# A change to a kernel

A Trainium2 kernel in raw Bass. Each change is traced through the code before it is run; then its result is given, and at the end why.

## The inputs

From the reference program:

~~~python
D_MODEL = 1024
BATCH = 1
SEQ = 512
DEPTH = 1
DEC_BATCH = 8
DEC_SEQ = 4
PAST_LEN = 1024
PAGE_SIZE = 128
D_MIX = D_MODEL
D_A = D_MIX // 4
G_A = 4
GD_A = D_A // G_A
CHUNK = 128
HEAD_DIM = 64
H_B = (D_MIX - D_A) // HEAD_DIM
D_B = H_B * HEAD_DIM
D_IN = 2 * D_A + 3 * D_B
DILATED = ((128, 1), (512, 4), (2048, 16))
WIN_MAX = max(w for w, _ in DILATED)
QBLK = 128
ROT_DIM = HEAD_DIM // 4
ROPE_THETA = 500000.0
PEER_HEADS = 8
N_KEYS = 128
N_EXPERTS = N_KEYS * N_KEYS
D_KEY = 256
DK_HALF = D_KEY // 2
TOPK = 16
TOK_BLK = 256
EPS = 1e-6
NEG = -1e30
kernel_name = "hybrid_gmlp_dilated_peer_step"
_drawn_inputs = setup_inputs
def setup_inputs(seed: int = 0) -> dict:
    key = jax.random.key(seed)
    ks = jax.random.split(key, 20)
    buf = min(WIN_MAX, PAST_LEN)
    f32 = jnp.float32
    nrm = lambda k, shape, sc: jax.random.normal(k, shape, f32) * sc
    return {
        "x_prompt": nrm(ks[0], (BATCH, SEQ, D_MODEL), 1.0),
        "x_sample": nrm(ks[1], (DEC_BATCH, DEC_SEQ, D_MODEL), 1.0),
        "cache_k_win": nrm(ks[2], (DEPTH, DEC_BATCH, buf, H_B, HEAD_DIM), 1.0),
        "cache_v_win": nrm(ks[3], (DEPTH, DEC_BATCH, buf, H_B, HEAD_DIM), 1.0),
        "attn_norm": 1.0 + nrm(ks[4], (DEPTH, D_MODEL), 0.02),
        "w_in": nrm(ks[5], (DEPTH, D_MODEL, D_IN), D_MODEL ** -0.5),
        "ln_v_g": 1.0 + nrm(ks[6], (DEPTH, D_A), 0.02),
        "ln_v_b": nrm(ks[7], (DEPTH, D_A), 0.02),
        "w_s": nrm(ks[8], (DEPTH, G_A, CHUNK, CHUNK), CHUNK ** -0.5),
        "b_s": 1.0 + nrm(ks[9], (DEPTH, G_A, CHUNK), 0.1),
        "w_out": nrm(ks[10], (DEPTH, D_MIX, D_MODEL), D_MIX ** -0.5),
        "ffn_norm": 1.0 + nrm(ks[11], (DEPTH, D_MODEL), 0.02),
        "peer_w_q": nrm(ks[12], (DEPTH, D_MODEL, PEER_HEADS * D_KEY), D_MODEL ** -0.5),
        "peer_sub_keys": nrm(ks[13], (DEPTH, PEER_HEADS, 2, N_KEYS, DK_HALF), DK_HALF ** -0.5),
        "peer_u": nrm(ks[14], (DEPTH, N_EXPERTS, D_MODEL), D_MODEL ** -0.5),
        "peer_v": nrm(ks[15], (DEPTH, N_EXPERTS, D_MODEL), 0.25),
        "final_norm": 1.0 + nrm(ks[16], (D_MODEL,), 0.02),
    }
def setup_inputs(seed=0):
    import zlib
    import numpy as np
    out = dict(_drawn_inputs(seed))
    spreads = {}
    factors = {'attn_norm': 2.829,
     'ln_v_g': 19.484,
     'ln_v_b': 20.205,
     'ffn_norm': 9.695,
     'final_norm': 23.367}
    for name, (base, spread) in spreads.items():
        noise = np.random.default_rng([zlib.crc32(name.encode()), seed]).standard_normal(out[name].shape)
        drawn = base * np.exp(spread * noise) if base else spread * noise
        out[name] = __import__('jax').numpy.asarray(drawn.astype(out[name].dtype))
    for name, factor in factors.items():
        out[name] = (out[name] * factor).astype(out[name].dtype)
    return out
~~~

## The kernel

This version passes the check below. Parts that the changes do not touch are left out, as marked.

~~~python
import math
from contextlib import ExitStack
import numpy as np
import concourse.bass as bass
from concourse import mybir
from concourse.alu_op_type import AluOpType as ALU
ACT = mybir.ActivationFunctionType
AX = mybir.AxisListType
F32 = mybir.dt.float32
U32 = mybir.dt.uint32
P = 128
D = 1024
KD = D // P
SEQ = 512
NB, NS = 8, 4
NSAMP = NB * NS
PAST = 1024
DA, DB, NH, HD = 256, 768, 12, 64
GA = 4
PAIRS = NH // 2
TOK = SEQ + NSAMP
TILES = [(t * P, P) for t in range(SEQ // P)] + [(SEQ, NSAMP)]
NT = len(TILES)
SAMP = NT - 1
HALF = DB // 2
CHUNKS = [("uv", 0, 2 * DA)] + [(n, 2 * DA + i * DB + j * HALF, HALF)
# ... lines 27 to 30 left out
STRIDED = 128
NEAR = 512
CK = STRIDED + NEAR
NEWK = NSAMP
SROWS = NH * NS
SCOLS = CK + NEWK
# ... lines 37 to 39 left out
HEADS = 8
NKEYS = 128
TOPK = 16
SLOTS = HEADS * TOPK
UR, VR, XR = 6, 12, 6
DG = 4
RING = 3
GROUPS = P // NSAMP
LINKS = 12
# ... lines 49 to 58 stand in the diff
          ident_c, logc_c, smask_c, snew_c, rope_c, iota_c, tril_c, blockm_c,
          y_p, y_s, k_p, v_p, k_s, v_s, gv_s):
    ctx = ExitStack()
    with ctx:
        def sb(name, n, dt=F32):
            return ctx.enter_context(nc.sbuf_tensor(name, [P, n], dt))
        def sem(name):
            return ctx.enter_context(nc.semaphore(name))
        area_w = sb("area_w", 16384)
        area_r = sb("area_r", 14720)
        area_t = sb("area_t", KD * TOK)
        area_x = sb("area_x", NT * D)
        area_v = sb("area_v", 6400)
        area_c = sb("area_c", 3328)
        def cut(area, a, *dims):
            n = math.prod(dims)
            v = area[:, a:a + n]
            if len(dims) == 2:
                v = v.rearrange("p (a b) -> p a b", a=dims[0])
            if len(dims) == 3:
                v = v.rearrange("p (a b c) -> p a b c", a=dims[0], b=dims[1])
            return v
# ... lines 81 to 92 stand in the diff
        s_first = cut(area_w, RING * PIECE + D, HEADS, 2 * NKEYS)
        cand = cut(area_w, RING * PIECE + 3 * D, TOPK * TOPK)
        cand_left = cut(area_w, RING * PIECE + 3 * D + 256, TOPK * TOPK)
        hot = cut(area_w, RING * PIECE + 3 * D + 512, 2 * TOPK * TOPK).rearrange("p (c i j) -> p c i j", c=2, i=TOPK)
        qT = cut(area_r, 0, PAIRS, TOK)
        kT = cut(area_r, PAIRS * TOK, PAIRS, TOK)
        u_ring = [cut(area_r, 2 * PAIRS * TOK + s * D, D) for s in range(UR)]
        v_ring = [cut(area_r, s * D, D) for s in range(VR - UR)] + u_ring
        x_ring = ([cut(area_r, s * 2 * D, 2 * D) for s in range(XR // 2)]
                  + [cut(area_r, 2 * PAIRS * TOK + s * 2 * D, 2 * D) for s in range(XR // 2)])
        keys = cut(area_r, 2 * PAIRS * TOK + UR * D, 2 * HEADS * NKEYS)
        h_stage = u_ring
        xn_first = u_ring[UR - 1]
        featT = cut(area_t, 0, KD, TOK)
        x_tile = [x_first] + [cut(area_x, t * D, D) for t in range(1, NT)]
# ... lines 108 to 113 stand in the diff
        REST = TOK - P
        q_col_rest = [cut(area_x, c * REST, REST) for c in range(2)]
        score = [cut(area_x, s * SCOLS, SCOLS) for s in range(SR)]
        probT = [cut(area_x, SR * SCOLS + s * 512, 512) for s in range(2)]
        score_first = [cut(area_r, 2 * PAIRS * TOK + s * P, P) for s in range(SR)]
        probT_first = [cut(area_r, 2 * PAIRS * TOK + (SR + s) * P, P) for s in range(4)]
        probT_pair = [cut(area_r, 2 * PAIRS * TOK + (SR + 2 * s) * P, 2 * P) for s in range(2)]
        QB = PAIRS * CG
        q_blk = [cut(area_x, SR * SCOLS + 1024 + s * QB, QB) for s in range(2)]
        OROWS = (NCG - 1) * CG + GROWS
        o_stage = cut(area_x, SR * SCOLS + 1024 + 2 * QB, DB // NCG)
        v_tok = cut(area_v, 0, NT, DB)
        u_tok = cut(area_v, NT * DB, NT, DA)
        vn = cut(area_v, NT * (DB + DA), NT, DA)
        xn_tile = [xn_first] + [cut(area_v, (t - 1) * D, D) for t in range(1, NT)]
# ... lines 129 to 167 left out
        hid_two = sb("hid", 2 * SLOTS)
        hid = [hid_two[:, s * SLOTS:(s + 1) * SLOTS] for s in range(2)]
# ... lines 170 to 187 left out
        x_cur = wide(1, D)
# ... lines 189 to 191 left out
        w_in_sem = [sem(f"w_in{s}") for s in range(RING)]
# ... lines 193 to 201 left out
        proj_done, proj_read = sem("proj_done"), sem("proj_read")
# ... lines 203 to 210 left out
        out_done, x2_ready, squared2, xn_ready = sem("out_done"), sem("x2_ready"), sem("squared2"), sem("xn_ready")
        xn_turned, xnT_ready = sem("xn_turned"), sem("xnT_ready")
        qz, wz = sem("qz"), sem("wz")
        q_done, q_copied = [sem(f"q_done{c}") for c in range(2)], [sem(f"q_copied{c}") for c in range(2)]
        s_done, s_ready = sem("s_done"), sem("s_ready")
        tops_exped = sem("tops_exped")
        u_landed = [sem(f"u_landed{s}") for s in range(UR)]
# ... lines 218 to 220 left out
                                                                sem("col_ready"), sem("diag_ready"))
        head_exped, head_gated, summed_den = sem("head_exped"), sem("head_gated"), sem("summed_den")
# ... lines 223 to 228 stand in the diff
        eid_ready, eidx_ready, eid_samp_ready = sem("eid_ready"), sem("eidx_ready"), sem("eid_samp_ready")
        eid_turned, eidT_ready = sem("eid_turned"), sem("eidT_ready")
# ... lines 231 to 233 left out
        NC = len(CHUNKS)
        UNITS = [(c, 0) for c in range(NC)] + [(c, t) for c in range(NC) for t in range(1, NT)]
        QK = [(c, t) for c, t in UNITS if CHUNKS[c][0] in "qk"]
# ... lines 237 to 240 left out
        MIX_AT = {0: 4} | {t: NC + 14 + 2 * (t - 1) for t in range(1, NT)}
        STATS_AT = {0: 0} | {t: NC + t - 1 for t in range(1, NT)}
        APPLY_AT = {t: STATS_AT[t] + (2 if t == 0 else 5) for t in range(NT)}
        ROTATE_AT, TURN_AT = {}, {}
        for c in range(NC):
            if CHUNKS[c][0] in "qk":
                a = NC + c * (NT - 1)
                ROTATE_AT[a + SAMP - 2] = c
                TURN_AT[a + SAMP], TURN_AT[a + SAMP + 1] = [qk_at[c, t] for t in (1, 2)], [qk_at[c, t] for t in (3, SAMP)]
        def q_of(i):
# ... lines 251 to 260 stand in the diff
        for pr in range(PAIRS):
            GROUP.append([len(ATT), len(ATT) + 1])
            ATT += [(2 * pr, 0), (2 * pr + 1, 0)]
        NG0, NU0 = len(GROUP), len(ATT)
        n_pairs = PAIRS * (NT - 2)
        for i in range(n_pairs):
            pr, t = i // (NT - 2), 1 + i % (NT - 2)
            GROUP.append([len(ATT), len(ATT) + 1])
            ATT += [(2 * pr, t), (2 * pr + 1, t)]
            if i % 2 == 1 and i // 2 < NB:
                GROUP.append([len(ATT)])
                ATT.append(("s", i // 2))
        NG = len(GROUP)
        samp_at = {b: ATT.index(("s", b)) for b in range(NB)}
        samp_group = {b: GROUP.index([samp_at[b]]) for b in range(NB)}
# ... lines 276 to 286 left out
        U_OF = [SLOTS] * (NT - 1) + [SLOTS // GROUPS]
        U_END = [sum(U_OF[:t + 1]) for t in range(NT)]
        V_OF = [n for _, n in TILES]
# ... lines 290 to 293 left out
        def by_pe(i):
            return i - sum(d < i for d in BY_DVE)
        def tile_of(i):
            return next(t for t in range(NT) if i < U_END[t])
        N_ITER = NG - NG0 + 3
# ... lines 299 to 304 stand in the diff
            sample = ATT[GROUP[i][0]][0] == "s"
            before = i + 1 < NG and ATT[GROUP[i + 1][0]][0] == "s"
# ... lines 307 to 312 left out
        def job_part(j):
            i, p = HEADS + JOBS_AHEAD + j // TOPK, {3: 0, 8: 1, 13: 2}.get(j % TOPK)
            return (i, p) if p is not None and i < len(JOBS) else None
        def job_tokens(i):
            ts = JOBS[i][1]
            return TILES[ts[0]][0], sum(TILES[t][1] for t in ts)
# ... lines 319 to 336 left out
        def _(sp):
            def load_x(t):
                a, n = TILES[t]
# ... lines 340 to 346 stand in the diff
                sp.dma_start(w_o_half[i], w_out[:, i * KD // 2:(i + 1) * KD // 2, :]).then_inc(w_out_in[i], 16)
            def load_wq(dst, h, landed):
                sp.dma_start(dst, w_q[:, h]).then_inc(landed, 16)
            def store_k(i):
                c, t = KS[i]
                a, n = TILES[t]
                sp.wait_ge(roped, qk_at[c, t] + 1)
                dst, a = (k_p, a) if t < SAMP else (k_s, 0)
                j = CHUNKS[c][1] - 2 * DA - DB
                sp.dma_start(dst[a:a + n, j:j + HALF], k_stage[i][0:n, :]).then_inc(k_out, 16)
# ... lines 357 to 359 left out
            part = KD // 2 * CHUNKS[0][2]
            sp.dma_start(area_w[:, 0:part], w_in[:, 0:part]).then_inc(w_first_in, 16)
            sp.dma_start(area_w[:, part:2 * part], w_in[:, part:2 * part]).then_inc(w_in_sem[0], 16)
            for m in range(1, RING):
                load_w(m)
            for m in range(RING, NC):
                sp.wait_ge(proj_done, units_through(m - RING))
                load_w(m)
                if m == RING:
                    sp.dma_start(gain[:], gains[0:1, :].broadcast_to([P, D])).then_inc(gain_in, 16)
                for t in {3: (1,), 4: (2, 3), 5: (4,)}.get(m, ()):
                    load_x(t)
            sp.wait_ge(proj_done, units_through(4))
            load_w_o(0)
            sp.wait_ge(proj_done, units_through(5))
            load_w_o(1)
            sp.wait_ge(proj_done, units_through(6))
            for h in range(2):
                load_wq(wq_first[h], h, wq_in[h])
# ... lines 379 to 398 stand in the diff
                sp.dma_start(kc[b % 2], k_cache[b][:, 0:PAIRS * CK].rearrange("p (r n) -> p r n", r=PAIRS)).then_inc(kc_in[b % 2], 16)
            def load_vc(b):
                if b % 2 == 0:
                    sp.dma_start(vc_even, v_cache[b][:, 0:CK // P, :]).then_inc(vc_in[0], 16)
                else:
                    sp.dma_start(vc_odd[0], v_cache[b][:, 0:VC_SPLIT, :]).then_inc(vc_in[1], 16)
                    sp.dma_start(vc_odd[1], v_cache[b][:, VC_SPLIT:CK // P, :]).then_inc(vc_in[1], 16)
# ... lines 406 to 414 stand in the diff
            for t, (a, n) in enumerate(TILES):
# ... lines 416 to 423 left out
            for b in range(NB):
                sp.wait_ge(scored, samp_at[b] + 1)
                if b + 2 < NB:
                    load_kc(b + 2)
                elif b == NB - 2:
                    load_w_o_cols(0)
                else:
                    sp.wait_ge(route_link, HEADS * LINKS)
# ... lines 432 to 443 left out
            for i in range(HEADS + 3, len(JOBS)):
                sp.wait_ge(q_done[1], i - 2)
                load_wq(wq_ring[(i - HEADS) % 3], JOBS[i][0], wq_again[(i - HEADS) % 3])
            sp.wait_ge(xn_ready, NT)
            sp.dma_start(gain[:], gains[2:3, :].broadcast_to([P, D])).then_inc(gain_in, 16)
# ... lines 449 to 458 left out
        def _(pe):
# ... lines 460 to 499 left out
            def project(u):
                c, t = UNITS[u]
                a, n = TILES[t]
                w = CHUNKS[c][2]
                m = c if u < NC else NC + c
# ... lines 505 to 511 stand in the diff
                    if u >= 3:
# ... lines 513 to 519 stand in the diff
                    if grouped(t):
                        cols = DA if c == 0 else P
                        for g in range(w // cols):
                            mm = pe.matmul(out_half(u)[CG * g:CG * g + n, 0:cols], featT[:, k, a:a + n],
                                           w_now[:, k, g * cols:(g + 1) * cols], start=(k == 0), stop=(k == KD - 1))
                    else:
                        mm = pe.matmul(out_half(u)[0:n, 0:w], featT[:, k, a:a + n], w_now[:, k, 0:w],
                                       start=(k == 0), stop=(k == KD - 1))
                mm.then_inc(proj_done, 1)
# ... lines 529 to 645 left out
            def project_first(k):
# ... lines 647 to 651 left out
                for c in range(2):
                    mm = pe.matmul(half(2 + c), featT[:, k, 0:P], w_o_half[k // m][:, k % m, c * 512:(c + 1) * 512],
                                   start=(k == 0), stop=(k == KD - 1))
                    if k == KD - 1:
                        mm.then_inc(out_done, 1)
# ... lines 657 to 667 left out
            def project_out(t, c, tokens=0):
# ... lines 669 to 689 left out
                mm.then_inc(out_done, 1)
                weigh_first(tokens)
            made = [0]
            def weigh_first(n):
                for j in range(made[0], made[0] + n):
                    weigh(j)
                made[0] += n
# ... lines 697 to 711 left out
            def queries(i, tokens=0):
                for c in range(2):
                    half_queries(i, c, tokens)
            def half_queries(i, c, tokens=0):
                h = JOBS[i][0]
                a, n = job_tokens(i)
                w = wq_first[h] if i < HEADS else wq_ring[(i - HEADS) % 3]
# ... lines 719 to 724 left out
                for k in range(KD):
                    mm = pe.matmul(half(4 + c)[:, 0:n], w[:, k, c * P:(c + 1) * P], featT[:, k, a:a + n],
                                   start=(k == 0), stop=(k == KD - 1))
                    if k == KD - 1:
# ... lines 729 to 735 stand in the diff
                    pe.wait_ge(q_copied[c], i + 1)
                for t in ts:
                    a, n = TILES[t]
                    k = score_at[t, h]
                    if k >= 2:
                        pe.wait_ge(s_ready, k - 1)
                    for c in range(2):
                        col = q_col_first[c] if i < HEADS else q_col_rest[c][:, a - first:a - first + n]
# ... lines 744 to 750 stand in the diff
            def turn_weights():
                pe.wait_ge(w_ready, 1)
                turn(half(7)[:, 0:P], hid[0], P).then_inc(w_turned, 1)
# ... lines 754 to 789 left out
            pe.wait_ge(proj_read, NC)
# ... lines 791 to 823 left out
            pe.wait_ge(proj_read, len(UNITS))
# ... lines 825 to 834 left out
            for t in range(2, NT + 1):
# ... lines 836 to 839 left out
                weigh_first(4)
            pe.wait_ge(xnT_ready, 2 * NT)
            pe.wait_ge(x2_ready, 2 * NT)
# ... lines 843 to 849 stand in the diff
                if t > 1:
                    start_sum(t)
                else:
                    pe.wait_ge(acc_read, 1)
                for j in range(U_OF[t]):
                    if X_END[t - 1] + j not in BY_DVE:
                        add_slot(t, j)
                    if t == 1 and job_part(j):
# ... lines 858 to 860 left out
                        else:
                            key_scores(i)
# ... lines 863 to 866 left out
        def _(act):
            def copy(out, src, scale=1.0):
                return nc.scalar.activation(out, src, ACT.Copy, scale=scale)
# ... lines 870 to 877 left out
            def square(t):
                n = TILES[t][1]
                act.wait_ge(x_in[t], 16)
                nc.scalar.activation(h_stage[t][0:n, :], x_tile[t][0:n, :], ACT.Square,
                                     accum_out=ssq[0:n, t:t + 1]).then_inc(summed, 1)
# ... lines 883 to 891 left out
            def copy_qkT(i):
# ... lines 893 to 898 left out
                copy(dst[:, b:b + 3, a:a + n], src).then_inc(qkT_ready, 1)
            def read_projection(u):
# ... lines 901 to 903 left out
                act.wait_ge(proj_done, u + 1)
                ps = out_half(u)
                unit = rstd[:, 0:1] if t == 0 else 1.0
                if kind == "uv":
                    copy(u_tok[0:n, t, :], ps[0:n, 0:DA], unit)
                    raw = ps[CG:CG + n, 0:DA] if grouped(t) else ps[0:n, DA:2 * DA]
                    copy(vn[0:n, t, :], raw, unit).then_inc(proj_read, 1)
# ... lines 911 to 933 left out
            def copy_gT(t):
# ... lines 935 to 937 left out
                copy(featT[:, 0:2, a:a + n], src).then_inc(gT_ready, 1)
            def exps(u):
# ... lines 940 to 942 left out
                nc.scalar.activation(score_of(u)[0:r, 0:n], score_of(u)[0:r, 0:n], ACT.Exp, bias=st[0:r, 0:1],
                                     scale=-1.0, accum_out=st[0:r, 2:3]).then_inc(exped, 1)
            def copy_pT(u):
# ... lines 946 to 949 left out
                if ATT[u][0] != "s":
                    copy(prob_of(u)[:, 0:n], half(4 + u % 2)[:, 0:n]).then_inc(pT_ready, 1)
                else:
                    m = CK // P * SROWS
                    copy(prob_of(u)[:, 0:m], half(4 + u % 2)[:, 0:m])
                    copy(prob_of(u)[0:NEWK, m:m + SROWS], half(4 + u % 2)[0:NEWK, m:m + SROWS]).then_inc(pT_ready, 1)
# ... lines 956 to 985 left out
            def copy_pair(g):
# ... lines 987 to 989 left out
                copy(probT_pair[g % 2], half(4 + g % 2)[:, 0:2 * P]).then_inc(pT_ready, 2)
            def store_pair(g):
                act.wait_ge(pv_done, 2 * g + 2)
                copy(featT[:, 2 + g, 0:P], half(6 + g % 2)[:, 0:P]).then_inc(att_ready, 2)
# ... lines 994 to 1024 left out
            def square_x2(t):
# ... lines 1026 to 1029 left out
                nc.scalar.activation(xn_tile[t][0:n, :], x_tile[t][0:n, :], ACT.Square,
                                     accum_out=ssq[0:n, t:t + 1]).then_inc(summed, 1)
                root(t, summed, NT + t, squared2)
            def copy_xnT(t):
                a, n = TILES[t]
                for i in range(2):
                    act.wait_ge(xn_turned, 2 * t + i + 1)
                    src = half(6 + i).rearrange("p (k n) -> p k n", k=4)[:, :, 0:n]
                    copy(featT[:, 4 * i:4 * i + 4, a:a + n], src).then_inc(xnT_ready, 1)
# ... lines 1039 to 1041 left out
            def copy_half_q(i, c):
                n = job_tokens(i)[1]
                act.wait_ge(q_done[c], i + 1)
# ... lines 1045 to 1047 left out
                copy(dst, half(4 + c)[:, 0:n]).then_inc(q_copied[c], 1)
            def copy_s(i):
                h, ts = JOBS[i]
                for t in ts:
# ... lines 1052 to 1054 left out
                    copy(s_of(t, h), half(6 + k % 2)[0:TILES[t][1], 0:2 * NKEYS], scale).then_inc(s_ready, 1)
            def read_out(t):
                n = TILES[t][1]
                for c in range(2):
                    act.wait_ge(out_done, 2 * t + c + 1)
                    for g, (lo, hi) in enumerate(OUT_COLS if t == SAMP else ((0, 512),)):
                        ins = copy(x_tile[t][0:n, c * 512 + lo:c * 512 + hi], half(4 + c)[CG * g:CG * g + n, 0:hi - lo])
                    ins.then_inc(x2_ready, 1)
            def exp_tops(t):
                n = TILES[t][1]
                act.wait_ge(route_link, (t + 1) * HEADS * LINKS)
                nc.scalar.activation(tops[0:n], tops[0:n], ACT.Exp).then_inc(tops_exped, 1)
            def exp_head(k):
                h = k % HEADS
                act.wait_ge(route_link, (k + 1) * LINKS)
# ... lines 1070 to 1076 stand in the diff
                act.wait_ge(wz, GROUPS)
                for g in range(GROUPS):
                    ins = copy(wd[g][:, 0:D:CG + 1], half(7)[:, CG * g:CG * (g + 1)])
                ins.then_inc(wd_ready, 1)
            def weigh_slot(t, j):
# ... lines 1082 to 1085 left out
                nc.scalar.activation(bent[:, j:j + 1], hid[t % 2][:, j:j + 1], ACT.Gelu).then_inc(bent_ready, 1)
# ... lines 1087 to 1091 left out
                copy(w_col[:, j:j + 1], g, bent[:, j:j + 1]).then_inc(col_ready, 1)
# ... lines 1093 to 1097 left out
                copy(diag[by_pe(i) % DG][:, 0:TILES[t][1]], eye, w_col[:, j:j + 1]).then_inc(diag_ready, 1)
            def read_sum(t):
                n = TILES[t][1]
                if t == 0:
                    act.wait_ge(v_free, VR + V_OF[0])
# ... lines 1103 to 1105 left out
                copy(x_tile[t][0:n, :], acc[0:n].rearrange("p a b -> p (a b)")).then_inc(acc_read, 1)
            def square_y(t):
# ... lines 1108 to 1111 left out
                    act.wait_ge(x_free, by_pe(X_END[t]))
                nc.scalar.activation(y_junk[0:n, :], sum_of(t), ACT.Square, accum_out=ssq[0:n, t:t + 1]).then_inc(summed, 1)
# ... lines 1114 to 1119 stand in the diff
            act.wait_ge(h_ready, 1)
            for u in range(NC):
                if u == NC - 1:
                    load_table(ACT.Exp)
                read_projection(u)
                if u >= 2 and UNITS[u - 2] in qk_at:
                    copy_qkT(qk_at[UNITS[u - 2]])
                if u == 1:
                    root_ln(0)
                for t in SQUARE_AT.get(u, ()):
# ... lines 1130 to 1139 left out
            for h in range(1, HEADS):
# ... lines 1141 to 1143 left out
                else:
                    copy_s(h - 1)
# ... lines 1146 to 1151 stand in the diff
                    read_projection(u)
                for t in range(1, NT):
                    if u == STATS_AT[t] + 4:
# ... lines 1155 to 1160 stand in the diff
                copy(wd[g].rearrange("p (a b) -> p a b", a=KD), ident[:].unsqueeze(1).to_broadcast([P, KD, P]), 0.0).then_inc(wz, 1)
            act.wait_ge(qz, 2)
# ... lines 1163 to 1180 left out
            for i in range(HEADS + 1, HEADS + JOBS_AHEAD):
                copy_s(i - 1)
# ... lines 1183 to 1188 stand in the diff
            ins.then_inc(eye_ready, 1)
            for t in range(1, NT):
                for j in range(U_OF[t]):
                    if t == SAMP and j == 0:
                        act.wait_ge(eye_ready, 1)
                    weigh_slot(t, j)
                    if t == 1 and j >= 4 and job_part(j - 4) and job_part(j - 4)[1] < 2:
# ... lines 1196 to 1203 stand in the diff
                        exp_head(FIRST[t] + j // TOPK + 1)
                    if t == SAMP - 1 and j == SLOTS - TOPK + 4:
# ... lines 1206 to 1211 left out
        def _(dve):
# ... lines 1213 to 1227 left out
            def invert_first():
                dve.wait_ge(squared, 1)
                then(vec.reciprocal(rstd[:, 0:1], rms[:, 0:1]))
                vec.tensor_scalar(rstd_q, rstd[:, 0:1], HD ** -0.5, None, ALU.mult).then_inc(h_ready, 1)
            def set_x_first():
                dve.wait_ge(squared2, 1)
                scaled_norm(0, x_cur, x_tile[0]).then_inc(xn_ready, 1)
# ... lines 1235 to 1279 left out
            def gate_u(t):
# ... lines 1281 to 1287 left out
                vec.tensor_tensor(u3, u3, out, ALU.mult).then_inc(gated, 1)
# ... lines 1289 to 1305 left out
            def normalise(u):
# ... lines 1307 to 1313 left out
                vec.tensor_scalar(score_of(u)[0:r, 0:n], score_of(u)[0:r, 0:n], st[0:r, 3:4], None,
                                  ALU.mult).then_inc(normed, 1)
# ... lines 1316 to 1329 left out
            def add_x(t):
                n = TILES[t][1]
                for c in range(2):
                    dve.wait_ge(out_done, 2 * t + c + 1)
                    xh = x_tile[t][0:n, c * 512:(c + 1) * 512]
                    vec.tensor_tensor(xh, xh, half(2 + c)[0:n, :], ALU.add).then_inc(x2_ready, 1)
            def route(k):
                t, h = k // HEADS, k % HEADS
                n = TILES[t][1]
                def linked(j):
                    wait_apart(dve, route_link, k * LINKS + j)
# ... lines 1341 to 1408 left out
                if t == 0:
# ... lines 1410 to 1412 left out
                    vec.tensor_scalar(eid[0:n, h * TOPK:(h + 1) * TOPK], e, 2.0, None, ALU.mult).then_inc(eid_ready, 1)
                    vec.tensor_scalar(eidx[0:n, h * TOPK:(h + 1) * TOPK], e, 2.0, 1.0, ALU.mult, ALU.add).then_inc(eidx_ready, 1)
# ... lines 1415 to 1433 left out
            def finish_head(k):
                t, h = k // HEADS, k % HEADS
                d = den[:, k - HEADS:k - HEADS + 1]
                dve.wait_ge(head_exped, k - HEADS + 1)
                if k >= 2 * HEADS:
                    dve.wait_ge(col_ready, (k - 2 * HEADS + 1) * TOPK)
                vec.reciprocal(d, d).then_inc(summed_den, 1)
                wait_apart(dve, summed_den, k - HEADS + 1)
                vec.tensor_scalar(gate[:, h * TOPK:(h + 1) * TOPK], tops[:, h, :], d, None, ALU.mult).then_inc(head_gated, 1)
            def copy_eidT():
                dve.wait_ge(eid_turned, 1)
                vec.tensor_copy(eidT[:, 0:SLOTS], half(6)[:, 0:P]).then_inc(eidT_ready, 1)
            def sample_indices():
                dve.wait_ge(eid_samp_ready, HEADS)
                a = (SAMP % 2) * SLOTS
                ins = to_groups(eid[:, a:a + NSAMP], eid_samp)
                then(ins)
# ... lines 1451 to 1457 stand in the diff
                    ins = vec.tensor_copy(x_cur, xn_tile[t])
                else:
                    for g in range(GROUPS):
                        ins = vec.tensor_copy(x_cur[g * NSAMP:(g + 1) * NSAMP, :], xn_tile[t][0:NSAMP, :])
                then(ins)
            def routings(ks):
                for k in ks:
                    yield from route(k)
                    yield
            def go_on(links, n=HEADS * NT * LINKS):
                for _ in range(n):
                    if next(links, SLOTS) == SLOTS:
                        break
            made_dots = [0]
            def dots_to(end):
# ... lines 1473 to 1478 stand in the diff
                                             op0=ALU.mult, op1=ALU.add,
                                             accum_out=hid[0][:, i:i + 1]).then_inc(u_free, 1)
            def dot(t, j):
# ... lines 1482 to 1484 left out
                u = x_ring[s][:, 0:D]
                vec.tensor_tensor_reduce(out=u, in0=u, in1=x_cur, scale=1.0, scalar=0.0, op0=ALU.mult, op1=ALU.add,
                                         accum_out=hid[t % 2][:, j:j + 1]).then_inc(hid_ready, 1)
            def add_rows(i):
                s, k, x = x_slot(i), BY_DVE.index(i), x_tile[1]
# ... lines 1490 to 1492 left out
                vec.scalar_tensor_tensor(out=x, in0=x_ring[s][:, D:2 * D], scalar=w_col[:, i:i + 1], in1=x,
                                         op0=ALU.mult, op1=ALU.add).then_inc(x_added, 1)
            def weights():
                dve.wait_ge(gelu_done, 1)
                vec.tensor_tensor(hid[0], hid[0], gate[:], ALU.mult).then_inc(w_ready, 1)
            def finish_y(t):
# ... lines 1499 to 1503 left out
                vec.scalar_tensor_tensor(out=y, in0=sum_of(t), scalar=s, in1=gain[0:n, :],
                                         op0=ALU.mult, op1=ALU.mult).then_inc(y_ready, 1)
# ... lines 1506 to 1513 left out
            vec.tensor_tensor(w3, w3, tril.unsqueeze(1).to_broadcast([P, GA, P]), ALU.mult).then_inc(ws_ready, 1)
# ... lines 1515 to 1528 left out
            vec.tensor_tensor(
# ... lines 1530 to 1532 left out
                ALU.mult).then_inc(wsb_ready, 1)
# ... lines 1534 to 1539 left out
            dve.wait_ge(xn_ready, 1)
            go_on(route(0))
# ... lines 1542 to 1547 stand in the diff
                go_on(links, 1)
            go_on(links)
            for u in range(NC, len(UNITS)):
# ... lines 1551 to 1555 left out
                elif UNITS[u] in qk_at and UNITS[u][1] == SAMP:
                    rotate(qk_at[UNITS[u]], u)
# ... lines 1558 to 1575 left out
            def experts_between(i, j):
# ... lines 1577 to 1579 left out
                go_on(links[0], 1)
                if j == 1 and i - NG0 == TOPS_ATT:
                    go_on(links[0])
                    finish_gates(0)
                for _ in range(dots_in_group(i, j)):
                    dots_to(min(made_dots[0] + 1, SLOTS))
                    go_on(links[0], 1)
            attend(NG0, NG, experts_between)
            dots_to(SLOTS)
# ... lines 1589 to 1591 left out
            weights()
            for t in range(1, NT):
# ... lines 1594 to 1602 stand in the diff
                    ks = ROUTE_STEP.get(g, [])
                    links = routings(ks)
                    for i in range(TOPK):
                        dot(t, h * TOPK + i)
                        if X_END[t - 1] + h * TOPK + i - 2 in BY_DVE:
                            add_rows(h * TOPK + i - 2)
                        if i == 3 and HEADS + 2 <= g + 1 < HEADS * SAMP:
# ... lines 1610 to 1619 stand in the diff
                    if g == 30:
# ... lines 1621 to 1625 left out
        def _(pool):
            def const(dst, src, landed):
                nc.gpsimd.dma_start(dst, src).then_inc(landed, 16)
            pool.wait_ge(w_in_sem[0], 16)
# ... lines 1630 to 1648 left out
                    in_offset=bass.IndirectOffsetOnAxis(ap=where, axis=0)).then_inc(landed[s], 16)
            single = uv_tab.rearrange("e (two d) -> (e two) d", two=2)
# ... lines 1651 to 1657 stand in the diff
                    pool.wait_ge(eidT_ready, 1)
                pool.wait_ge(v_free, j + 1)
                tok = (j % GROUPS) * NSAMP + j // GROUPS
                gather(v_ring, j % VR, single, eidT[:, tok:tok + 1], v_landed)
            def gather_both(t, j):
# ... lines 1663 to 1665 left out
                if i < XR:
                    pool.wait_ge(v_free, V_OF[0] + 2 * i + 2)
                else:
                    if i - XR in BY_DVE:
                        pool.wait_ge(x_added, BY_DVE.index(i - XR) + 1)
                    else:
# ... lines 1672 to 1679 stand in the diff
                for j in range(U_OF[t]):
                    gather_both(t, j)
def counts_log(dist, reach):
    c = sum(((dist >= 0) & (dist <= w // d * d) & (dist % d == 0) & reach).astype(np.int64) for w, d in BRANCHES)
# ... lines 1684 to 1709 left out
def kernel(x_prompt, x_sample, cache_k_win, cache_v_win, attn_norm, w_in, ln_v_g, ln_v_b, w_s, b_s, w_out,
# ... lines 1711 to 1718 left out
    kc = f(cache_k_win)[0].reshape(NB, PAST, DB)[:, order].transpose(0, 2, 1).reshape(NB, PAIRS, P, PAST).transpose(0, 2, 1, 3)
# ... lines 1720 to 1746 left out
~~~

## The check

Each version is built for the chip and then run in the instruction-level simulator with its race detector on. The run must end, and the outputs must be finite and agree with the reference within bounds. A version can fail by a data race, a semaphore race, a deadlock, NaN or inf, wrong values, a read of memory that it has not written, or a refusal by the build. The simulator fills memory that was never written with NaN and refuses most reads of bytes that still belong to an earlier tile. The race detector takes semaphore waits and drains, with what follows from them, as order. Queue order serves between TensorE's matmuls and transposes, except in the row-tile case below; on another engine it does not order a compute instruction's write after an earlier compute instruction's read, whatever the distance. It also counts as data races, when nothing orders them, two engines on one PSUM bank and 32-partition quadrant, reads included; two matmuls from different row tiles of one tiling mode into one bank and quadrant; and two Pool instructions in which different Q7 cores both read or both write the same 16 partitions, the cores being counted from each operand's start partition. A wait on an engine's compute instruction covers its earlier compute instructions. Most reads of SBUF or PSUM bytes last written under another tensor's name are refused, padding included.

## Change 1, to the kernel above

~~~diff
--- before.py
+++ after.py
@@ -49,10 +49,11 @@
 STEPS = [HEADS] * (NT - 1) + [HEADS // GROUPS]
 FIRST = [sum(STEPS[:t]) for t in range(NT)]
 NSTEP = sum(STEPS)
-DOTS_FIRST, DOTS_PROJ = 16, 84
+DOTS_FIRST, DOTS_PROJ = 10, 78
+BY_POOL = [17, 23, 29, 35, 41, 47, 53, 59]
 ROUTE_PROJ = {1: 2, 7: 3, 13: 4, 20: 5}
 ROUTE_ATT = {1: 6, 7: 7}
-ROUTE_STEP = {8: [9, 10]} | {g: [g + 2] for g in range(9, 24)} | {g: [2 * g - 22, 2 * g - 21] for g in range(24, 31)}
+ROUTE_STEP = {g: [g + 2] for g in range(8, 24)} | {g: [2 * g - 22, 2 * g - 21] for g in range(24, 31)}
 TOPS_ATT = 16
 JOBS_AHEAD = 3
 def build(nc, x_p, x_s, k_cache, v_cache, gains, gain_cols, w_in, ln_gb, w_sT, b_sT, w_out, w_q, keysT, uv_tab,
@@ -81,12 +82,12 @@
         PIECE = KD * 512
         w_o_half = [cut(area_w, (1 + i) * PIECE, KD // 2, D) for i in range(2)]
         WQ = KD * 2 * P
-        wq_first = [cut(area_w, h * WQ, KD, 2 * P) for h in range(2 * RING)] + [cut(area_v, DB, KD, 2 * P), cut(area_x, 5 * HALF, KD, 2 * P)]
-        kc = [cut(area_w, (1 + s) * PIECE, PAIRS, CK) for s in range(2)]
+        wq_first = [cut(area_w, (((h // 2) % RING) * 2 + h % 2) * WQ, KD, 2 * P) for h in range(HEADS)]
+        kc = [cut(area_w, 2 * s * PIECE, PAIRS, CK) for s in range(2)]
         VC_SPLIT = 3
-        vc_even = cut(area_w, 0, CK // P, DB)
+        vc_even = cut(area_w, PIECE, CK // P, DB)
         vc_odd = [cut(area_v, NT * DB, VC_SPLIT, DB), cut(area_c, 1408, CK // P - VC_SPLIT, DB)]
-        w_o_cols = [cut(area_w, (1 - c) * PIECE, KD, 512) for c in range(2)]
+        w_o_cols = [cut(area_w, c * PIECE, KD, 512) for c in range(2)]
         wq_ring = [cut(area_w, 2 * PIECE + a, KD, 2 * P) for a in (0, WQ, 2 * WQ + D)]
         s_rest = cut(area_w, 0, NT - 1, HEADS, 2 * NKEYS)
         x_first = cut(area_w, RING * PIECE, D)
@@ -108,6 +109,7 @@
         SR = 4
         k_stage = [cut(area_x, (s if s < 2 else s + 3) * HALF, HALF) for s in range(2 * NT)]
         q_stage = [cut(area_x, s * HALF, HALF) for s in (2, 3, 4, 12, 9, 10, 11, 8)]
+        x_copy = cut(area_v, DB, D)
         rope_a, rope_b = [cut(area_v, NT * DB - 2 * 3 * 96 + s * 3 * 96, 3 * 96) for s in range(2)]
         q_stage_first = [cut(area_r, 2 * PAIRS * TOK + (UR - 1) * D + s * HALF, HALF) for s in range(2)]
         q_col_first = [cut(area_x, 2 * HALF + c * P, P) for c in range(2)]
@@ -223,6 +225,7 @@
         eye_ready, numbered = sem("eye_ready"), sem("numbered")
         x_added, rest_added = sem("x_added"), sem("rest_added")
         u_free, v_free = sem("u_free"), sem("v_free")
+        x_copied, multiplied, pool_summed = sem("x_copied"), sem("multiplied"), sem("pool_summed")
         gelu_done, w_ready, w_turned, wd_ready = sem("gelu_done"), sem("w_ready"), sem("w_turned"), sem("wd_ready")
         passed = sem("passed")
         samp_gates = sem("samp_gates")
@@ -251,10 +254,6 @@
             return q_stage_first[i] if i < 2 else q_stage[i - NQ0]
         def out_half(u):
             return half(u % 3) if u < NC else half((u - NC) % 2)
-        def piece(m):
-            return m % RING if m < NC else (m - NC) % RING
-        def loads_through(m):
-            return sum(piece(i) == piece(m) for i in range(m + 1))
         def units_through(m):
             return m + 1 if m < NC else NC + (NT - 1) * (m - NC + 1)
         ATT, GROUP = [], []
@@ -299,6 +298,12 @@
         ROOM = [1 if t == SAMP else {"uv": 10, "q": 6, "k": 6, "v": 8}[CHUNKS[c][0]] for c, t in UNITS[NC:]]
         def dots_by_unit(u):
             return DOTS_FIRST + (DOTS_PROJ - DOTS_FIRST) * sum(ROOM[:u - NC + 1]) // sum(ROOM)
+        def u_freed(i):
+            return UR + sum(j not in BY_POOL for j in range(i + 1))
+        SUM_AT = {}
+        for i in BY_POOL:
+            u = 1 + next(u for u in range(NC, len(UNITS)) if dots_by_unit(u) > i)
+            SUM_AT.setdefault(u, []).append(i)
         def dots_in_group(i, j):
             if not NG0 <= i < NG:
                 return 0
@@ -340,7 +345,7 @@
                 src = x_p[a:a + n, :] if t < SAMP else x_s
                 sp.dma_start(x_tile[t][0:n, :], src).then_inc(x_in[t], 16)
             def load_w(m):
-                s = piece(m)
+                s = m % RING
                 _, a, n = CHUNKS[m % NC]
                 sp.dma_start(cut(area_w, s * PIECE, KD * n), w_in[:, KD * a:KD * (a + n)]).then_inc(w_in_sem[s], 16)
             def load_w_o(i):
@@ -379,20 +384,20 @@
             sp.dma_start(keys, keysT).then_inc(keys_in, 16)
             sp.wait_ge(h_ready, NT)
             sp.dma_start(gain[:], gains[1:2, :].broadcast_to([P, D])).then_inc(gain_in, 16)
-            for h in range(2 * RING, HEADS):
+            sp.wait_ge(out_done, 2)
+            for h in range(2, 6):
                 load_wq(wq_first[h], h, wq_in[h])
-            sp.wait_ge(out_done, 2)
-            for h in range(2, 2 * RING):
+            sp.wait_ge(q_done[1], 2)
+            for h in range(6, HEADS):
                 load_wq(wq_first[h], h, wq_in[h])
+            for i in range(2):
+                store_k(i)
             for m in range(NC, 2 * NC):
                 if m < NC + RING:
-                    sp.wait_ge(q_done[1], 2 + 2 * (m - NC))
+                    sp.wait_ge(q_done[1], 4 + 2 * (m - NC))
                 else:
                     sp.wait_ge(proj_done, units_through(m - RING))
                 load_w(m)
-                if m == NC:
-                    for i in range(2):
-                        store_k(i)
             for i in range(2, 2 * NT):
                 store_k(i)
             def load_kc(b):
@@ -406,9 +411,9 @@
             def load_w_o_cols(c):
                 sp.dma_start(w_o_cols[c], w_out[:, :, c * 512:(c + 1) * 512]).then_inc(w_out_again[c], 16)
             sp.wait_ge(proj_done, units_through(2 * NC - 3))
+            load_kc(1)
+            sp.wait_ge(proj_done, units_through(2 * NC - 2))
             load_kc(0)
-            sp.wait_ge(proj_done, units_through(2 * NC - 2))
-            load_kc(1)
             sp.wait_ge(proj_done, len(UNITS))
             load_vc(0)
             sp.wait_ge(proj_read, len(UNITS))
@@ -505,7 +510,7 @@
                 if u == 0:
                     pe.wait_ge(w_first_in, 16)
                 elif t <= 1:
-                    pe.wait_ge(w_in_sem[piece(m)], 16 * loads_through(m))
+                    pe.wait_ge(w_in_sem[m % RING], 16 * (m // RING + 1))
                 if u < NC:
                     if u == 0:
                         pe.wait_ge(hT_ready, 1)
@@ -513,7 +518,7 @@
                         pe.wait_ge(proj_read, u - 2)
                 elif u >= NC + 2:
                     pe.wait_ge(proj_read, u - 1)
-                w_now = cut(area_w, piece(m) * PIECE, KD, w)
+                w_now = cut(area_w, (m % RING) * PIECE, KD, w)
                 for k in range(KD):
                     if u == 0 and k == KD // 2:
                         pe.wait_ge(w_in_sem[0], 16)
@@ -729,7 +734,7 @@
                         mm.then_inc(q_done[c], 1)
                     if k % 4 == 3:
                         weigh_first(tokens)
-            def key_scores(i, tokens=0):
+            def key_scores(i):
                 h, ts = JOBS[i]
                 first = TILES[ts[0]][0]
                 for c in range(2):
@@ -744,7 +749,6 @@
                         ps = half(6 + k % 2)[0:n, c * NKEYS:(c + 1) * NKEYS]
                         mm = pe.matmul(ps, col, keys[:, (2 * h + c) * NKEYS:(2 * h + c + 1) * NKEYS], start=True, stop=True)
                     mm.then_inc(s_done, 1)
-                    weigh_first(min(tokens, V_OF[0] - made[0]))
             def turn_eid():
                 pe.wait_ge(eidx_ready, HEADS)
                 turn(half(6)[:, 0:P], eidx[:], P).then_inc(eid_turned, 1)
@@ -843,7 +847,7 @@
             queries(HEADS, 4)
             for i in range(HEADS + 1, HEADS + JOBS_AHEAD):
                 queries(i, 4)
-                key_scores(i - 1, 2)
+                key_scores(i - 1)
             key_scores(HEADS + JOBS_AHEAD - 1)
             weigh_first(V_OF[0] - made[0])
             for t in range(1, NT):
@@ -1070,7 +1074,8 @@
                 nc.scalar.activation(tops[:, h, :], tops[:, h, :], ACT.Exp,
                                      accum_out=den[:, k - HEADS:k - HEADS + 1]).then_inc(head_exped, 1)
             def gelu():
-                act.wait_ge(u_free, UR + SLOTS)
+                act.wait_ge(u_free, u_freed(SLOTS - 1))
+                act.wait_ge(pool_summed, len(BY_POOL))
                 nc.scalar.activation(hid[0], hid[0], ACT.Gelu).then_inc(gelu_done, 1)
             def copy_weights():
                 act.wait_ge(w_turned, 1)
@@ -1114,6 +1119,10 @@
                 act.wait_ge(summed, 2 * NT + t + 1)
                 nc.scalar.activation(rms[0:n, t:t + 1], ssq[0:n, t:t + 1], ACT.Sqrt, scale=1.0 / D,
                                      bias=eps[0:n, :]).then_inc(y_squared, 1)
+            def sum_products(i):
+                s = i % UR
+                act.wait_ge(multiplied, BY_POOL.index(i) + 1)
+                nc.scalar.activation(u_ring[s], u_ring[s], ACT.Copy, accum_out=hid[0][:, i:i + 1]).then_inc(pool_summed, 1)
             act.wait_ge(eps_set, 1)
             load_table(ACT.Sqrt)
             square(0)
@@ -1146,6 +1155,7 @@
                 copy_half_q(h, 1)
                 if h == 1:
                     copy_turned(4)
+                    copy(x_copy, x_cur).then_inc(x_copied, 1)
             copy_s(HEADS - 1)
             for u in range(NC, len(UNITS) + 2):
                 if u < len(UNITS):
@@ -1155,6 +1165,8 @@
                         root_ln(t)
                 for i in TURN_AT.get(u, ()):
                     copy_qkT(i)
+                for i in SUM_AT.get(u, ()):
+                    sum_products(i)
             for t in range(1, NT):
                 copy_gT(t)
             def clear(g):
@@ -1183,6 +1195,7 @@
                 copy_q(i)
             copy_s(HEADS + JOBS_AHEAD - 1)
             exp_head(HEADS)
+            exp_head(HEADS + 1)
             read_sum(0)
             for g in range(GROUPS):
                 ins = copy(eye_samp[CG * g:CG * (g + 1), :], ident[CG * g:CG * (g + 1), CG * g:CG * (g + 1)])
@@ -1196,8 +1209,6 @@
                         copy_half_q(*job_part(j - 4))
                     if t == 1 and j >= 1 and job_part(j - 1) and job_part(j - 1)[1] == 2:
                         copy_s(job_part(j - 1)[0])
-                    if t == 1 and j == TOPK - 3:
-                        exp_head(HEADS + 1)
                     if j == 5:
                         square_y(t - 1)
                     if j % TOPK == 1 and HEADS + 2 <= FIRST[t] + j // TOPK + 1 < HEADS * SAMP:
@@ -1451,7 +1462,7 @@
                 dve.sem_inc(eid_ready, STEPS[SAMP])
             def set_x(t):
                 if t >= 1:
-                    dve.wait_ge(u_free, UR + SLOTS)
+                    dve.wait_ge(u_free, u_freed(SLOTS - 1))
                 if t >= 2:
                     dve.wait_ge(hid_ready, X_END[t - 1])
                 if t < SAMP:
@@ -1473,6 +1484,8 @@
                 while made_dots[0] < end:
                     i = made_dots[0]
                     made_dots[0] += 1
+                    if i in BY_POOL:
+                        continue
                     s = i % UR
                     dve.wait_ge(u_landed[s], 16 * (i // UR + 1))
                     vec.tensor_tensor_reduce(out=u_ring[s], in0=u_ring[s], in1=x_cur, scale=1.0, scalar=0.0,
@@ -1542,6 +1555,7 @@
             dve.wait_ge(h_turned, NT)
             dve.wait_ge(xn_turned, 2)
             dve.sem_inc(u_free, UR)
+            dve.wait_ge(x_copied, 1)
             links = route(1)
             for i in range(DOTS_FIRST):
                 dots_to(i + 1)
@@ -1594,9 +1608,10 @@
                 norm_x2(t)
             dve.wait_ge(xn_ready, 2)
             set_x(1)
-            go_on(route(HEADS))
+            go_on(routings([HEADS, HEADS + 1]))
             dve.wait_ge(w_turned, 1)
             finish_head(HEADS)
+            finish_head(HEADS + 1)
             for t in range(1, NT):
                 for h in range(STEPS[t]):
                     g = FIRST[t] + h
@@ -1610,10 +1625,8 @@
                             finish_head(g + 1)
                         if g == HEADS * SAMP - 1 and i == 8:
                             finish_gates(SAMP)
-                        if i >= TOPK - LINKS - 1 or g == HEADS:
+                        if i >= TOPK - LINKS - 1:
                             go_on(links, len(ks))
-                        if g == HEADS and i == TOPK - 2:
-                            finish_head(HEADS + 1)
                     go_on(links)
                     if h == 1:
                         finish_y(t - 1)
@@ -1651,7 +1664,10 @@
             def gather_u(i):
                 if i % TOPK == 0:
                     pool.wait_ge(eid_ready, i // TOPK + 1)
-                pool.wait_ge(u_free, i + 1)
+                if i - UR in BY_POOL:
+                    pool.wait_ge(pool_summed, BY_POOL.index(i - UR) + 1)
+                else:
+                    pool.wait_ge(u_free, u_freed(i - UR))
                 gather(u_ring, i % UR, single, eid[:, i:i + 1], u_landed)
             def gather_v(j):
                 if j == 0:
@@ -1672,8 +1688,15 @@
                         pool.wait_ge(x_free, by_pe(i - XR) + 1)
                 a = (t % 2) * SLOTS + j
                 gather(x_ring, x_slot(i), uv_tab, eid[:, a:a + 1], x_landed)
+            def multiply(i):
+                s = i % UR
+                pool.wait_ge(x_copied, 1)
+                pool.wait_ge(u_landed[s], 16 * (i // UR + 1))
+                nc.gpsimd.tensor_tensor(u_ring[s], u_ring[s], x_copy, ALU.mult).then_inc(multiplied, 1)
             for i in range(U_END[0]):
                 gather_u(i)
+                if i - 4 in BY_POOL:
+                    multiply(i - 4)
             for j in range(V_OF[0]):
                 gather_v(j)
             for t in range(1, NT):
~~~

### Trace

1. The diff in order:
   - Dot counts become 10 and 78. `BY_POOL` holds dots 17, 23 … 59. `ROUTE_STEP` starts differently.
   - `wq_first` now lies wholly in `area_w`, and the slots of `kc`, `vc_even` and `w_o_cols` move.
   - New `x_copy = cut(area_v, DB, D)`.
   - New semaphores `x_copied`, `multiplied`, `pool_summed`.
   - `piece` and `loads_through` go; `m % RING` and `m // RING + 1` replace them.
   - New `u_freed` and `SUM_AT`.
   - SP: `load_wq`, `store_k` and `load_kc` are reordered.
   - PE: `key_scores` loses `tokens`.
   - ACT: new `sum_products`, a copy of `x_cur`, and an earlier `exp_head(HEADS + 1)`.
   - DVE: Pool's dots are skipped, there is a wait on `x_copied`, and two routings run up front.
   - Pool: new `multiply`; the wait in `gather_u` changes.

2. Query weights. PIECE is 4096 and WQ 2048 columns. Heads 0,1 take slot 0, heads 2,3 slot 1, heads 4,5 slot 2, heads 6,7 slot 0 again. Heads 2 to 5 load after `sp.wait_ge(out_done, 2)`, when the two `w_o_half` slots have been read. Heads 6,7 load after `q_done[1]` reaches 2, so heads 0 and 1 are consumed. Matmuls complete in program order by the Trainium skill's TensorE page, which covers the c = 0 half. Closed.

3. Second pass of `w_in`. m = 7 goes to slot 1 after `q_done[1]` ≥ 4 (heads 2,3); m = 8 to slot 2 after ≥ 6; m = 9 to slot 0 after ≥ 8. Semaphore counts: slot 1 receives m = 1, 4, 7, and `16 * (7 // 3 + 1)` = 48, which agrees. The last chunks m = 11, 12, 13 use slots 2, 0, 1. `load_kc(1)` at 2*PIECE follows chunk 11, `load_kc(0)` at 0 follows chunk 12, and `vc_even` at PIECE follows all units. Each kc needs 6*640 = 3840 of 4096 columns. Closed.

4. Counting of `u_free`. For i = 0, `u_freed(-6)` is 6, met by `dve.sem_inc(u_free, UR)`. Gather 21 waits `u_freed(15)` = 22, which is dots 0 to 15 done. Gather 22 waits `u_freed(16)` = 23. Gather 23 waits instead for `pool_summed` ≥ 1, because 17 is in `BY_POOL`. No skipped dot increments `u_free`, so the counts agree. `gelu` waits for both kinds.

5. Deadlock question: can ACT block at `sum_products(17)`? ROOM sums to 31 + 38 + 38 + 50 = 157 if the chunks run uv, q, q, k, k, v, v. `dots_by_unit` is 14 at u = 7, 18 at u = 8, 22 at u = 9. So 17 is summed at u = 9. Multiply 17 stands after gather 21, which needs dot 15 only, and DVE reaches that at u = 8. The last, 59, follows gather 63, which needs head 3's ids (`ROUTE_PROJ` starts head 3 at step 7) and dot 57. ACT sums it at u = 29. No cycle appears in the printed lines.

6. Operand legality: `nc.gpsimd.tensor_tensor(u_ring[s], u_ring[s], x_copy, ALU.mult)` has SBUF operands only, F32, shape [128, 1024]. The ACT copy with `accum_out` writes its own column of `hid[0]`. Legal.

7. First write of `x_copy`: ACT copies `x_cur` after `copy_turned(4)` at h = 1, then raises `x_copied`, and Pool waits for it before each multiply. So the data exists before the first read. The opposite question remains: what else writes those bytes before the last multiply?

8. `x_copy` covers columns 768 to 1791 of `area_v`. `v_tok = cut(area_v, 0, NT, DB)` puts tile 1 at 768 to 1535 and tile 2 at 1536 to 2303. These tiles are outputs of the second pass's v units. The rest of the `CHUNKS` line is not printed, but the chunk order can be bounded: the first-pass loop runs `copy_qkT` for `UNITS[u - 2]` with u ≤ 6, so q and k lie in chunks up to 4, and v is chunks 5 and 6.

9. Hand run of the late units. `dots_by_unit`: u = 25 gives 10 + 68*106//157 = 55; u = 26 (S = 107) gives 56; u = 27 (S = 115) gives 59; u = 28 (S = 123) gives 63. Hence 53 is summed at u = 26, after DVE's u = 25 quota. For 59, 59 > 59 is false at u = 27, so the first unit is 28 and `SUM_AT` is 29.

10. Unit u = 27 is NC + 5*4, that is (5, 1): the first v half of token tile 1, which belongs in columns 768 to 1151. Unit 28 is tile 2, columns 1536 to 1919. The ACT loop runs `read_projection(27)`, then 28, then 29, and only after that `sum_products(59)` with its wait `multiplied` ≥ 8. At u = 27 ACT has waited for `multiplied` ≥ 7 only (dot 53, at u = 26).

11. Is multiply 59 early enough by another path? Pool issues it after gather 63, which waits for `u_freed(57)`, so for DVE dot 57. DVE's quota at u = 26 is 56 dots (0 to 55), and dot 57 falls in unit 27. So multiply 59 starts in or after DVE's unit 27 work, about when the v write happens. Nothing printed holds the v write until it ends.

12. Could an omitted line close it? The body of `read_projection` for v is left out, yet it carries no change, and `multiplied` and `pool_summed` are new names. `multiplied` is waited for only in `sum_products`. `pool_summed` 59 comes after unit 29's read on ACT, so its waiters cannot order unit 27. If v is evacuated by DVE instead, and DVE sees Pool's progress only through `u_landed`, gather 63, which feeds dots up to 63, precedes multiply 59. A write by either engine stays unordered with Pool's read of `x_copy`.

13. Remaining places. `exp_head(HEADS + 1)` waits for `route_link` ≥ 120, and DVE now runs `routings([HEADS, HEADS + 1])` before it needs `w_turned`; the scores of jobs 8 to 10 are copied before. `finish_head(HEADS + 1)` waits for `head_exped` ≥ 2. `weigh_first(V_OF[0] - made[0])` still makes up all the tokens. `k_stage` stores wait for `roped`. Nothing fails there.

14. Weighing. The write of `v_tok` tile 1 against Pool's multiply 59 reading `x_copy` is unordered on the waits shown, and the race detector reports it whatever the timing. If the write in fact lands first, values are also wrong, but the race is met first. No deadlock or illegal operand competes. The forecast is a data race in `area_v`.

Verdict before the run: it fails with a data race (chance of passing: 10 in 100).

### Result

The version failed with a data race.

~~~text
RaceCondition: Single-core race (core 0)
READ(area_v) without proper synchronization with prior op WRITE(area_v) which is Activation instruction #142, but this READ is only synchronized with Activation instructions through #141.
Prior Instruction I-4740 : ACT Activation wait:S[proj_done]>=28 out=[dt.float32@area_v_set+768:[[6400, 128], [1, 384]]] in=[dt.float32@bank0_set:[[1024, 128], [1, 384]], 0, 1, 0] func=ActivationFunctionType.Copy  update:S[proj_read]++1
Current Instruction I-12669 :  PL TensorTensor wait:S[u_landed5]>=160 out=[dt.float32@area_r_set+11648:[[14720, 128], [1, 1024]]] in=[dt.float32@area_r_set+11648:[[14720, 128], [1, 1024]], dt.float32@area_v_set+768:[[6400, 128], [1, 1024]]] op=AluOpType.mult  update:S[multiplied]++1
~~~

## Trying a fix

Steps 10 and 11 found it. The ACT copy waiting `proj_done` >= 28 is unit 27, writing `area_v` from 768. Pool's `u_landed5` >= 160 means multiply 59 reading `x_copy`. Pool's last product must be waited for before unit 27; shifting `BY_POOL` by one ring turn does so.

~~~diff
--- before.py
+++ after.py
@@ -51,5 +51,5 @@
 NSTEP = sum(STEPS)
 DOTS_FIRST, DOTS_PROJ = 10, 78
-BY_POOL = [17, 23, 29, 35, 41, 47, 53, 59]
+BY_POOL = [11, 17, 23, 29, 35, 41, 47, 53]
 ROUTE_PROJ = {1: 2, 7: 3, 13: 4, 20: 5}
 ROUTE_ATT = {1: 6, 7: 7}
~~~

Dot 53 becomes the eighth product, so ACT waits for `multiplied` >= 8 at u = 26, before any v write. Dot 11 is summed at u = 8; its multiply follows gather 15, which needs only dot 9 of the first ten. All products stay in slot 5, and `u_freed` and `SUM_AT` follow the list. Gather 17 now waits for that sum, without a visible cycle. A later fault hidden by the race is the main risk. Chance of passing: 76 in 100.

The patched version passed the check.

The run confirms that the reported race is gone and that no other fault shows in the check; the patched version was not run on a chip. The patch cures the fault: ACT waits for the last multiply at u = 26, before unit 27. All eight Pool products stay; dot 59 returns to DVE and dot 11 moves to Pool. The try's "before any v write" holds for the second pass only: the first pass writes v of tile 0 earlier, in columns 0 to 767, which `x_copy` does not cover. The order still hangs on `dots_by_unit(25)` = 55 exceeding 53, with no wait tied to the `v_tok` write itself.

## Why change 1 failed

The rule comes from the check: where Pool reads bytes that ACT is to overwrite, waits must order the write after the read, directly or through other engines. The message names the write as the prior instruction and Pool's read as the current one, so in the simulator's order the write came first. Before change 1 DVE did all these dots from `x_cur`, and no `x_copy` lay in `area_v`.

A chip could be harmed too: the Trainium skill's overview page says engines synchronize only through semaphores, so dot 59 could multiply by v values. No chip run shows it.

The trace in hindsight. The forecast was right, by the reported pair. Steps 8 to 11 decided it, and their numbers hold when recounted: 10 + 68*115//157 = 59, and 63 at u = 28.

Step 8's chunk order and step 12's v body rested on left-out lines; the message settles what the case needs, since ACT itself writes the first v half of tile 1. Step 11's placing of dot 57 in DVE's unit 27 rests on left-out lines too, for the call that applies `dots_by_unit` on DVE is not printed; the missing wait on ACT does not depend on it. Step 12's "DVE sees Pool's progress only through `u_landed`" is too wide, since ACT waits for `multiplied` and DVE waits for ACT's increments, but it is not needed.

To carry over. When a change puts a new long-lived copy into bytes that later output reuses, find the copy's last reader on each engine and check that waits, direct or through other engines, order every overwriting instruction after it, running any schedule arithmetic to its last entry.
